# A change to a kernel

A Trainium2 kernel in Tile for eight cores. Each change is traced through the code before it is run; then its result is given, and at the end why.

## The inputs

From the reference program:

~~~python
D_MODEL = 2048
BATCH = 1
SEQ = 256
DEPTH = 1
DIFF_HEADS = 8
DIFF_HEAD_DIM = 64
DIFF_V_DIM = 2 * DIFF_HEAD_DIM
DIFF_WIDTH = DIFF_HEADS * DIFF_V_DIM
SWA_Q_HEADS = 16
SWA_KV_HEADS = 4
SWA_GROUP = SWA_Q_HEADS // SWA_KV_HEADS
SWA_HEAD_DIM = 64
SWA_WIDTH = SWA_Q_HEADS * SWA_HEAD_DIM
SWA_KV_WIDTH = SWA_KV_HEADS * SWA_HEAD_DIM
WINDOW = 128
Q_BLOCK = 128
D_FF = 5504
NORM_EPS = 1e-6
N_BRANCHES = 2
NEG_INF = -1e30
COL_SIZES = (DIFF_WIDTH, DIFF_WIDTH, DIFF_WIDTH, SWA_WIDTH, SWA_KV_WIDTH, SWA_KV_WIDTH, N_BRANCHES * D_MODEL)
IN_COLS = DIFF_WIDTH * 3 + SWA_WIDTH + 2 * SWA_KV_WIDTH + N_BRANCHES * D_MODEL
kernel_name = "hybrid_diffattn_swa_sink_gated_macaron"
_drawn_inputs = setup_float32
def setup_float32(seed: int = 0) -> dict:
    key = jax.random.key(0)
    ks = jax.random.split(key, 20)
    f32 = jnp.float32
    def w(k, shape, fan_in):
        return jax.random.normal(k, shape, f32) * (fan_in ** -0.5)
    def gain(k, dim):
        return 1.0 + 0.02 * jax.random.normal(k, (DEPTH, dim), f32)
    return {
        "x": jax.random.normal(ks[0], (BATCH, SEQ, D_MODEL), f32),
        "ffn1_norm_pre": gain(ks[1], D_MODEL),
        "ffn1_w_in": w(ks[2], (DEPTH, D_MODEL, 2 * D_FF), D_MODEL),
        "ffn1_w_out": w(ks[3], (DEPTH, D_FF, D_MODEL), D_FF),
        "ffn1_norm_post": gain(ks[4], D_MODEL),
        "mix_norm_pre": gain(ks[5], D_MODEL),
        "w_in": w(ks[6], (DEPTH, D_MODEL, IN_COLS), D_MODEL),
        "diff_lambda": 0.1 * jax.random.normal(ks[7], (DEPTH, 4, DIFF_HEAD_DIM), f32),
        "diff_subln": gain(ks[8], DIFF_V_DIM),
        "swa_sinks": 0.5 * jax.random.normal(ks[9], (DEPTH, SWA_Q_HEADS), f32),
        "w_branch_diff": w(ks[10], (DEPTH, DIFF_WIDTH, D_MODEL), DIFF_WIDTH),
        "w_branch_swa": w(ks[11], (DEPTH, SWA_WIDTH, D_MODEL), SWA_WIDTH),
        "w_out": w(ks[12], (DEPTH, D_MODEL, D_MODEL), D_MODEL),
        "mix_norm_post": gain(ks[13], D_MODEL),
        "ffn2_norm_pre": gain(ks[14], D_MODEL),
        "ffn2_w_in": w(ks[15], (DEPTH, D_MODEL, 2 * D_FF), D_MODEL),
        "ffn2_w_out": w(ks[16], (DEPTH, D_FF, D_MODEL), D_FF),
        "ffn2_norm_post": gain(ks[17], D_MODEL),
    }
def setup_float32(seed=0):
    import zlib
    import numpy as np
    out = dict(_drawn_inputs(seed))
    spreads = {}
    factors = {'ffn1_norm_pre': 3.036,
     'ffn1_norm_post': 4.606,
     'diff_subln': 11.218,
     'swa_sinks': 17.708,
     'mix_norm_post': 10.917,
     'ffn2_norm_pre': 18.579,
     'ffn2_norm_post': 117.278}
    for name, (base, spread) in spreads.items():
        noise = np.random.default_rng([zlib.crc32(name.encode()), seed]).standard_normal(out[name].shape)
        drawn = base * np.exp(spread * noise) if base else spread * noise
        out[name] = __import__('jax').numpy.asarray(drawn.astype(out[name].dtype))
    for name, factor in factors.items():
        out[name] = (out[name] * factor).astype(out[name].dtype)
    return out
def setup_inputs():
    return {k: jnp.asarray(v).astype(jnp.bfloat16) for k, v in setup_float32(0).items()}
~~~

## The kernel

This version passes the check below.

~~~python
import math
import numpy as np
import concourse.bass as bass
from concourse import mybir
BF = mybir.dt.bfloat16
F32 = mybir.dt.float32
ACT = mybir.ActivationFunctionType
OP = mybir.AluOpType
AX = mybir.AxisListType
ET = mybir.EngineType
P = 128
NKT = 16
def pos(k):
    return (k % 2) * 8 + k // 2
DFF = 688
NJ = 6
EPS = 1e-6
ALL8 = ("core_a", "core_b", "hbm")
def input_shard_spec():
    return {
        "ffn1_w_out": (None, ALL8, None),
        "ffn2_w_out": (None, ALL8, None),
        "w_branch_diff": (None, None, ALL8),
        "w_branch_swa": (None, None, ALL8),
        "w_out": (None, ALL8, None),
        "swa_sinks": (None, ALL8),
    }
def _bias_table():
    i = np.arange(P)[:, None].astype(np.float64)
    j = np.arange(P)[None, :].astype(np.float64)
    prev, diag = P + i - j, i - j
    out = np.zeros((8, P, 3, 256), np.float32)
    for r in range(8):
        s = 2.0 ** (-8.0 * (r + 1) / 8)
        out[r, :, 0, :128] = -s * prev
        out[r, :, 0, 128:] = np.where(diag >= 0, -s * diag, -1e30)
        for h in range(2):
            s = np.float32(2.0 ** (-8.0 * (2 * r + h + 1) / 16))
            out[r, :, 1 + h, :128] = np.where(prev < 128, -s * prev, -1e30)
            out[r, :, 1 + h, 128:] = np.where(diag >= 0, -s * diag, -1e30)
    return out.reshape(8 * P, 768)
def _consts_bf():
    import ml_dtypes
    c = np.zeros((P, 400), np.float32)
    c[:, 0:128] = np.eye(P)
    c[:, 128:256] = 1.0
    for p in range(P):
        c[p, 256 + p % 16] = 1.0
    e = np.zeros((P, 8, P), np.float32)
    for c_ in range(8):
        for p in range(P):
            e[p, c_, c_ * 16 + p % 16] = 1.0
    return np.concatenate([c[:, :272], e.reshape(P, 1024)], 1).astype(ml_dtypes.bfloat16)
def _own_sel():
    import ml_dtypes
    c = np.zeros((8, P, 16), np.float32)
    for r in range(8):
        for t in range(16):
            c[r, 16 * r + t, t] = 1.0
    return c.reshape(8 * P, 16).astype(ml_dtypes.bfloat16)
def kernel(tc, ins, outs):
    nc = tc.nc
    pid = nc.partition_id()
    out = outs[0]
    bias_d = nc.inline_tensor(_bias_table(), name="bias_tab")
    cbf_d = nc.inline_tensor(_consts_bf(), name="const_bf")
    own_d = nc.inline_tensor(_own_sel(), name="own_sel")
    G8 = [list(range(8))]
    x = ins["x"]
    with (
        tc.sbuf_pool(name="per", bufs=1) as per,
        tc.sbuf_pool(name="wk", bufs=2) as wk,
        tc.psum_pool(name="ps", bufs=1) as ps,
        tc.manual_schedule(engines={ET.PE, ET.Activation, ET.DVE, ET.SP, ET.Pool}),
    ):
        def pa(dtype=F32):
            return ps.tile([P, 512 if dtype == F32 else 1024], dtype, tag="a", bufs=6, name="pa")
        def po(dtype=F32):
            return ps.tile([P, 512 if dtype == F32 else 1024], dtype, tag="o", bufs=2, name="po")
        loads = []
        def ld(out, in_, depth=None):
            d = nc.sync.dma_start(out=out, in_=in_)
            if depth is not None and len(loads) >= depth:
                tc.add_manual_dep(d.ins, loads[-depth].ins.name,
                                  mybir.DependencyInfo(mybir.DependencyClass.Sync, mybir.DependencyReason.DATA),
                                  reason="bounded load queue")
            loads.append(d)
        cbf = per.tile([P, 1296], BF, name="cbf")
        graw = per.tile([80, 128], BF, name="graw")
        xr = [per.tile([P, 2048], BF, name=f"xr{h}") for h in range(2)]
        W1 = [per.tile([P, 2, DFF], BF, name=f"w1_{k}") for k in range(NKT)]
        WR = per.tile([P, NKT, 2, 64], BF, name="wr")
        W2 = [per.tile([P, 2048], BF, name=f"w2_{j}") for j in range(NJ)]
        bias = per.tile([P, 3, 256], F32, name="bias")
        own = per.tile([P, 16], BF, name="own")
        subln = per.tile([P, 128], BF, name="subln")
        lamr = per.tile([P, 256], BF, name="lamr")
        snk = per.tile([P, 2], BF, name="snk")
        WM = [per.tile([P, 4, 1152], BF, name=f"wm{g}") for g in range(4)]
        WO = per.tile([P, 2, 2048], BF, name="wo")
        gains = per.tile([P, 96], F32, name="gains")
        gperm = per.tile([P, 96], F32, name="gperm")
        gpp = per.tile([P, 2, 16], F32, name="gpp")
        gfin = per.tile([P, 256], BF, name="gfin")
        XT = [per.tile([P, NKT, P], BF, name=f"xt{h}") for h in range(2)]
        RB = [per.tile([P, P], F32, name=f"rb{h}") for h in range(2)]
        RR0 = [per.tile([P, 1], F32, name=f"rr{h}") for h in range(2)]
        XRES = [per.tile([P, NKT, 16], F32, name=f"xres{h}") for h in range(2)]
        identf = per.tile([P, P], F32, name="identf")
        onesf = per.tile([P, P], F32, name="onesf")
        modf = per.tile([P, P], F32, name="modf")
        cst = per.tile([P, 4], F32, name="cst")
        KT = per.tile([P, 2, 2, P], BF, name="kt_all")
        QZ = [per.tile([P, 4, P], BF, name=f"qz{h}") for h in range(2)]
        VV = per.tile([P, 2, 192], BF, name="vv")
        GT = [per.tile([P, 4, P], F32, name=f"gt{h}") for h in range(2)]
        RCV = [per.tile([P, 2048], BF, name=f"rcv{h}") for h in range(2)]
        HB = [per.tile([P, 2048], BF, name=f"hb{h}") for h in range(2)]
        OBT = [per.tile([P, 2048], BF, name=f"ob{h}") for h in range(2)]
        RBX = [[per.tile([P, P], F32, name=f"rbx{s}{h}") for h in range(2)] for s in range(2)]
        OB = [t[:].rearrange("p (r f) -> p r f", r=8) for t in OBT]
        FB = HB
        YP = xr
        WB = [XT[i][:].rearrange("p k t -> p (k t)").rearrange("p (r c) -> p r c", r=8) for i in range(2)]
        ident, ones, sel = cbf[:, 0:128], cbf[:, 128:256], cbf[:, 256:272]
        selc = cbf[:, 272:1296].rearrange("p (c m) -> p c m", c=8)
        wz = WO[:, 0, 0:512]
        nc.vector.memset(wz, 0.0)
        def warm(n):
            o = po()
            for _ in range(n):
                nc.tensor.matmul(o[:], wz[:, 0:P], wz, start=True, stop=True)
        nc.scalar.dma_start(out=graw[0:16, :], in_=ins["ffn1_norm_pre"][0, :].rearrange("(k d) -> k d", k=16))
        ld(cbf[:, 0:272], cbf_d[:, 0:272])
        for q in range(2):
            ld(xr[0][:, q * 1024:(q + 1) * 1024], x[0, 0:128, q * 1024:(q + 1) * 1024])
        for i, n in enumerate(["ffn1_norm_post", "mix_norm_pre", "mix_norm_post", "ffn2_norm_pre"]):
            nc.scalar.dma_start(out=graw[16 * i + 16:16 * i + 32, :], in_=ins[n][0, :].rearrange("(k d) -> k d", k=16))
        nc.scalar.preload_act_table_set("natural_log_exp_and_others")
        HT = [per.tile([P, NJ, P], BF, name=f"ht{h}") for h in range(2)]
        nc.gpsimd.memset(WR[:, :, :, 48:64], 0.0)
        nc.gpsimd.memset(W2[5][:, :], 0.0)
        for h in range(2):
            nc.gpsimd.memset(HT[h][:, 5, :], 0.0)
        for h in range(2):
            nc.gpsimd.memset(QZ[h][:].rearrange("p a t -> p (a t)"), 0.0)
        def load_w1(name, depth, mid=None):
            src = ins[name][0].rearrange("k (g c) -> k g c", g=2)
            for k in range(NKT):
                if depth is None:
                    ld(W1[k][:], src[k * P:(k + 1) * P, :, bass.ds(pid * DFF, DFF)])
                else:
                    for g in range(2):
                        ld(W1[k][:, g, :], src[k * P:(k + 1) * P, g, bass.ds(pid * DFF, DFF)], depth)
                if mid and k in mid:
                    mid[k]()
        def pack_rem(k):
            nc.gpsimd.tensor_copy(WR[:, k, :, 0:48], W1[k][:, :, 640:DFF])
        def load_w2(name, depth):
            w = 1024 if depth is None else 512
            for q in range(2048 // w):
                for j in range(NJ):
                    n = min(P, DFF - j * P)
                    cs = slice(q * w, q * w + w)
                    ld(W2[j][:n, cs], ins[name][0, j * P:j * P + n, cs], depth)
        def load_x1():
            ld(xr[1][:], x[0, 128:256, :])
            ld(own[:], own_d[bass.ds(pid * P, P), :])
        load_w1("ffn1_w_in", None, {1: load_x1})
        load_w2("ffn1_w_out", None)
        wi = ins["w_in"][0]
        half = pid // 2
        D, DG, DB = 6, 6, 5
        def load_qkv():
            for g in range(4):
                if g == 2:
                    ld(lamr[:], ins["diff_lambda"].rearrange("o a d -> o (a d)").broadcast_to([P, 256]))
                    ld(snk[:], ins["swa_sinks"][0:1, :].broadcast_to([P, 2]))
                    ld(subln[:], ins["diff_subln"][0:1, :].broadcast_to([P, 128]))
                rows = wi[g * 512:(g + 1) * 512, :].rearrange("(k p) c -> p k c", p=P)
                for k in range(4):
                    n = 4 if g < 2 else 2
                    for s in range(0, 4, n):
                        ld(WM[g][:, k, 128 * s:128 * (s + n)].rearrange("p (s c) -> p s c", s=n),
                           rows[:, k, 1024 * s:1024 * (s + n)].rearrange("p (s c) -> p s c", s=n)[:, :, bass.ds(pid * 128, 128)], 4 if g < 2 else 6)
                for s in range(2):
                    ld(WM[g][:, :, 512 + 64 * s:576 + 64 * s], rows[:, :, bass.ds(half * 64 + (4096 + 256 * s), 64)], D)
        def load_gates():
            for s in range(2):
                for g in range(4):
                    rows = wi[g * 512:(g + 1) * 512, :].rearrange("(k p) c -> p k c", p=P)
                    for k in range(0, 4, 2):
                        ld(WM[g][:, k:k + 2, 640 + 256 * s:896 + 256 * s],
                           rows[:, k:k + 2, bass.ds(pid * 256 + (4608 + 2048 * s), 256)], DG)
        def load_small():
            ld(bias[:].rearrange("p a b -> p (a b)"), bias_d[bass.ds(pid * P, P), :], D)
        def load_branch():
            for i, n in enumerate(["w_branch_diff", "w_branch_swa"]):
                for q in range(4):
                    ld(WB[i][:, 2 * q:2 * q + 2, :], ins[n][0, 256 * q:256 * q + 256, :].rearrange("(k p) c -> p k c", p=P), DB)
            for q in range(4):
                for j in range(2):
                    ld(WO[:, j, q * 512:(q + 1) * 512], ins["w_out"][0, j * P:(j + 1) * P, q * 512:(q + 1) * 512], DB)
        def load_late_small():
            ld(cbf[:, 272:1296], cbf_d[:, 272:1296], D)
            for c in range(8):
                ld(gfin[16 * c:16 * c + 16, :], ins["ffn2_norm_post"][0:1, 256 * c:256 * c + 256].broadcast_to([16, 256]), D)
        load_qkv()
        load_small()
        load_gates()
        GN = {n: i for i, n in enumerate(["pre1", "post1", "prem", "postm", "pre2"])}
        G1 = gains[:, 0:16]
        def gq(n):
            return gperm[:, 16 * GN[n]:16 * GN[n] + 16]
        for i, v in enumerate([EPS, math.log(0.5), math.log(0.8)]):
            nc.vector.memset(cst[:, i:i + 1], v)
        LB = {1.0: 0.0, 0.5: cst[:, 1:2], 0.8: cst[:, 2:3]}
        def rpow(dst, src, n, post):
            nc.scalar.activation(dst, src, ACT.Ln, bias=cst[:, 0:1], scale=1.0 / n)
            nc.scalar.activation(dst, dst, ACT.Exp, bias=LB[post], scale=-0.5)
        def sigm(dst, src):
            nc.vector.tensor_scalar(src, src, -43.0, None, OP.max)
            nc.scalar.activation(dst, src, ACT.Exp, scale=-1.0)
            nc.scalar.activation(dst, dst, ACT.Ln, bias=1.0)
            nc.scalar.activation(dst, dst, ACT.Exp, scale=-1.0)
        warm(7)
        gp = po(BF)
        nc.tensor.transpose(gp[:, 0:16], graw[0:16, :], ident[0:16, 0:16])
        nc.vector.tensor_copy(gains[:, 0:16], gp[:, 0:16])
        def gains_rest():
            gp = po(BF)
            nc.tensor.transpose(gp[:, 0:80], graw[:], ident[0:80, 0:80])
            nc.vector.tensor_copy(gains[:, 16:80], gp[:, 16:80])
            nc.vector.tensor_copy(gperm[:, 0:80].rearrange("p (n j c) -> p n j c", n=5, j=2), gains[:, 0:80].rearrange("p (n c j) -> p n j c", n=5, j=2))
            nc.vector.tensor_tensor(gpp[:, 0, :], gq("post1"), gq("prem"), OP.mult)
            nc.vector.tensor_tensor(gpp[:, 1, :], gq("postm"), gq("pre2"), OP.mult)
        def stage0_t(h):
            for q in range(2):
                tp = po(BF)
                for k in range(8):
                    kk = q * 8 + k
                    nc.tensor.transpose(tp[:, k * P:(k + 1) * P], xr[h][:, kk * P:(kk + 1) * P], ident)
                for q2 in range(2):
                    ks = slice(q * 8 + q2 * 4, q * 8 + q2 * 4 + 4)
                    nc.vector.tensor_tensor(
                        XT[h][:, ks, :], tp[:, q2 * 512:(q2 + 1) * 512].rearrange("p (k t) -> p k t", k=4),
                        G1[:, ks].unsqueeze(2).broadcast_to([P, 4, P]), OP.mult)
        def stage0_ss(h):
            ss = wk.tile([P, 1], F32, name="ss0")
            nc.scalar.activation(WO[:, h, :], xr[h][:], ACT.Square, accum_out=ss[:])
            rpow(RR0[h][:], ss[:], 2048, 1.0)
            return ss
        def stage0_s(h):
            dg = wk.tile([P, P], F32, bufs=1, name="dg")
            nc.vector.tensor_scalar(dg[:], identf[:], RR0[h][:], None, OP.mult)
            rp = po()
            nc.tensor.matmul(rp[:, 0:128], onesf[:], dg[:], start=True, stop=True)
            nc.scalar.copy(RB[h][:], rp[:, 0:128])
            op_ = po()
            for k in range(NKT):
                nc.tensor.matmul(op_[:, pos(k) * 16:(pos(k) + 1) * 16], xr[h][:, k * P:(k + 1) * P], own[:], start=True, stop=True)
            nc.scalar.copy(XRES[h][:].rearrange("p k t -> p (k t)"), op_[:, 0:256])
        class FfnIn:
            def __init__(self, h, xsrc):
                self.x = xsrc
                self.hT = HT[h]
                self.b = [pa() for _ in range(3)]
            def k(self, k):
                for t in range(10):
                    nc.tensor.matmul(
                        self.b[t // 4][:, (t % 4) * P:(t % 4 + 1) * P], W1[k][:, t % 2, (t // 2) * P:(t // 2 + 1) * P], self.x(k),
                        start=(k == 0 and t % 4 == 0), stop=(k == NKT - 1), skip_group_check=True)
            def rem(self):
                for k in range(NKT):
                    nc.tensor.matmul(self.b[2][:, 2 * P:3 * P], WR[:, k].rearrange("p g c -> p (g c)"), self.x(k),
                                     start=False, stop=(k == NKT - 1), skip_group_check=True)
            def silu(self, rb):
                hT = self.hT
                parts = []
                for b in range(2):
                    v = self.b[b][:].rearrange("p (j g t) -> p j g t", j=2, g=2)
                    parts.append((v[:, :, 0, :], v[:, :, 1, :], hT[:, 2 * b:2 * b + 2, :], P, 2))
                v = self.b[2][:].rearrange("p (j t) -> p j t", j=4)
                parts.append((v[:, 0:1, :], v[:, 1:2, :], hT[:, 4:5, :], P, 1))
                parts.append((v[0:48, 2:3, :], v[64:112, 2:3, :], hT[0:48, 5:6, :], 48, 1))
                def fin(i, g1, th):
                    gg, uu, hh, n, c = parts[i]
                    nc.vector.tensor_tensor(th[:n], th[:n], g1[:n], OP.mult)
                    nc.vector.tensor_tensor(hh, uu, th[:n], OP.mult)
                prev = None
                gs = wk.tile([P, 4, P], F32, tag="k2a", bufs=1, name="gs")
                ts = wk.tile([P, 4, P], F32, tag="k2b", bufs=1, name="ts")
                for i, (gg, uu, hh, n, c) in enumerate(parts):
                    if i < 2:
                        g1, th = gs[:, 2 * i:2 * i + 2, :], ts[:, 2 * i:2 * i + 2, :]
                    else:
                        g1 = wk.tile([P, c, P], F32, tag=f"g1{i}", bufs=1, name="g1")
                        th = wk.tile([P, c, P], F32, tag=f"th{i}", bufs=1, name="th")
                    nc.vector.tensor_tensor(g1[:n], gg, rb[:n, :].unsqueeze(1).broadcast_to([n, c, P]), OP.mult)
                    sigm(th[:n], g1[:n])
                    if prev:
                        fin(*prev)
                    prev = (i, g1, th)
                    yield
                fin(*prev)
                yield
        with tc.collective(replica_groups=G8, shared_outs=[t[:] for t in [*RCV, *HB, *OBT, *RBX[0], *RBX[1]]], sems=26) as cc:
            sems = list(cc.sems)
            def send(dst, src, **kw):
                s = sems.pop(0)
                inc = cc.remote_dma_broadcast_einops(dst, src, remote_sem=s, **kw)
                cc.wait_inc(s, inc, acquire=[dst])
            def project(h, lhs, rhs, nk, rr, alloc):
                yp = YP[h]
                sc = rr if rr is not None else 1.0
                for c in range(8):
                    cs = slice(c * 256, c * 256 + 256)
                    o = alloc()
                    for j in range(nk):
                        nc.tensor.matmul(o[:, 0:256], lhs(j), rhs(j)[:, cs], start=(j == 0), stop=(j == nk - 1))
                        if j < nk - 1:
                            yield
                    if c % 2 == 0:
                        nc.vector.tensor_scalar(yp[:, cs], o[:, 0:256], sc, None, OP.mult)
                    else:
                        nc.scalar.mul(yp[:, cs], o[:, 0:256], sc)
                    if c in (3, 7):
                        hs = slice((c - 3) * 256, (c + 1) * 256)
                        send(RCV[h][:, hs], yp[:, hs], rearrange="R (S p) f -> S (R p) f")
                    yield
            def ffn_out(h, hT, rr):
                return project(h, lambda j: hT[:, j, :], lambda j: W2[j][:, :], NJ, rr, pa)
            def colsum(src):
                sq = wk.tile([P, 256], BF, tag="sq", name="sq")
                nc.scalar.activation(sq[:], src, ACT.Square)
                return sq
            def colsum_mm(sq):
                sp = po()
                for k in range(NKT):
                    nc.tensor.matmul(sp[:, 0:16], ones, sq[:, k * 16:(k + 1) * 16], start=(k == 0), stop=(k == NKT - 1))
                return sp
            def b16(v):
                return v.unsqueeze(1).broadcast_to([P, NKT, 16])
            def bk(v):
                return v.unsqueeze(2).broadcast_to([P, NKT, 16])
            RRX = {}
            def chain(s, h, post, pre, scale):
                rcv = RCV[h]
                xgp = wk.tile([P, NKT, 16], F32, tag="xgp", name="xgp")
                nc.gpsimd.tensor_tensor(xgp[:], XRES[h][:], bk(gq(pre)), OP.mult)
                q3 = wk.tile([P, NKT, 3, 16], BF, tag="q3", bufs=1, name="q3")
                nc.gpsimd.tensor_tensor(q3[:, :, 2, :], XRES[h][:], XRES[h][:], OP.mult)
                yield
                yt = po()
                for k in range(NKT):
                    nc.tensor.matmul(yt[:, pos(k) * 16:(pos(k) + 1) * 16], rcv[:, k * P:(k + 1) * P], sel, start=True, stop=True)
                y3 = yt[:, 0:256].rearrange("p (k t) -> p k t", k=NKT)
                sq = colsum(yt[:, 0:256])
                yg = wk.tile([P, NKT, 16], F32, tag="yg", bufs=1, name="yg")
                nc.vector.tensor_tensor(yg[:], y3, bk(gpp[:, s, :]), OP.mult)
                yx = wk.tile([P, NKT, 16], F32, tag="yx", bufs=1, name="yx")
                nc.vector.tensor_tensor(yx[:], y3, bk(gq(post)), OP.mult)
                nc.scalar.activation(q3[:, :, 1, :], yx[:], ACT.Square)
                nc.vector.tensor_tensor(q3[:, :, 0, :], yx[:], XRES[h][:], OP.mult)
                yield
                sp = colsum_mm(sq)
                r = wk.tile([P, 16], F32, tag="r", name="r")
                rpow(r[:], sp[:, 0:16], 2048, scale)
                nc.vector.tensor_tensor(yg[:], yg[:], b16(r[:]), OP.mult)
                hn = wk.tile([P, NKT, 16], BF, tag="hn", name="hn")
                nc.vector.tensor_tensor(hn[:], yg[:], xgp[:], OP.add)
                send(HB[h][:].rearrange("p (r f) -> p r f", r=8), hn[:].rearrange("p k t -> p (k t)"), repeat="R p f -> S p R f")
                yield
                s3 = po()
                for k in range(NKT):
                    nc.tensor.matmul(s3[:, 0:48], ones, q3[:, k].rearrange("p a t -> p (a t)"), start=(k == 0), stop=(k == NKT - 1))
                u = wk.tile([P, 16], F32, tag="u", name="u")
                nc.vector.tensor_tensor(u[:], s3[:, 16:32], r[:], OP.mult)
                nc.vector.scalar_tensor_tensor(u[:], s3[:, 0:16], 2.0, u[:], OP.mult, OP.add)
                nc.vector.tensor_tensor(u[:], u[:], r[:], OP.mult)
                nc.vector.tensor_tensor(u[:], u[:], s3[:, 32:48], OP.add)
                nc.vector.tensor_scalar(u[:], u[:], 0.0, None, OP.max)
                r2 = wk.tile([P, 16], F32, tag="r2", name="r2")
                rpow(r2[:], u[:], 2048, 1.0)
                send(RBX[s][h][:].rearrange("p (r f) -> p r f", r=8), r2[:], repeat="R p f -> S p R f")
                nc.gpsimd.tensor_tensor(yx[:], yx[:], b16(r[:]), OP.mult)
                nc.gpsimd.tensor_tensor(XRES[h][:], yx[:], XRES[h][:], OP.add)
                yield
                rp = po()
                nc.tensor.matmul(rp[:, 0:1], RBX[s][h][0:1, :], onesf[0:1, 0:1], start=True, stop=True)
                rr = wk.tile([P, 2], F32, tag=f"rrx{s}", name="rr")
                nc.scalar.copy(rr[:, 0:1], rp[:, 0:1])
                nc.scalar.mul(rr[:, 1:2], rp[:, 0:1], 0.125)
                RRX[s, h] = rr
                yield
            def final_res(h):
                xt = pa()
                for j in range(2):
                    nc.tensor.transpose(xt[:, j * P:(j + 1) * P], XRES[h][:, j * 8:(j + 1) * 8, :].rearrange("p k t -> p (k t)"), identf[:])
                xf = wk.tile([P, NKT, 16], F32, tag="xgp", name="xf")
                nc.scalar.copy(xf[:].rearrange("p k t -> p (k t)"), xt[:, 0:256])
                return xf
            def final_norm(h, xf):
                rcv = RCV[h]
                yt = pa()
                for c in range(8):
                    nc.tensor.matmul(yt[:, 0:256], selc[:, c, :], rcv[:, c * 256:(c + 1) * 256], start=(c == 0), stop=(c == 7))
                jq = wk.tile([P, 256], BF, tag="sq", name="jq")
                sf = wk.tile([P, 1], F32, tag="sf", name="sf")
                RRX["sq", h] = nc.scalar.activation(jq[:], yt[:, 0:256], ACT.Square, accum_out=sf[:])
                yg = wk.tile([P, 256], F32, tag="yg", bufs=1, name="ygf")
                nc.vector.tensor_tensor(yg[:], yt[:, 0:256], gfin[:], OP.mult)
                yield
                sp = pa()
                nc.tensor.matmul(sp[:, 0:1], modf[:], sf[:], start=True, stop=True)
                r = wk.tile([P, 1], F32, tag="rf", name="rf")
                rpow(r[:], sp[:, 0:1], 2048, 0.5)
                xff = xf[:].rearrange("p k t -> p (k t)")
                xo = wk.tile([P, 256], BF, tag="xo", name="xo")
                nc.vector.scalar_tensor_tensor(xo[:], yg[:], r[:], xff, OP.mult, OP.add)
                for q in range(2):
                    send(FB[h][:, q * 1024:(q + 1) * 1024], xo[64 * q:64 * q + 64, :], repeat="R (c t) f -> S (R t) (c f)", sizes={"c": 4})
                    if h == 1:
                        store(1, q)
                yield
            def store(h, q, after=None):
                cs = slice(q * 1024, q * 1024 + 1024)
                d = nc.sync.dma_start(out=out[0, h * P:(h + 1) * P, cs], in_=FB[h][:, cs])
                if after is not None:
                    tc.add_manual_dep(d.ins, after.ins.name,
                                      mybir.DependencyInfo(mybir.DependencyClass.Sync, mybir.DependencyReason.DATA),
                                      reason="store behind the last exchange")
            def hsrc(h):
                return lambda k: HB[h][:].rearrange("p (r f) -> p r f", r=8)[:, :, pos(k) * 16:(pos(k) + 1) * 16]
            def wm(k):
                return WM[k // 4][:, k % 4, :]
            def mix_unit(o, col, h):
                hs = hsrc(h)
                for k in range(NKT):
                    nc.tensor.matmul(o, wm(k)[:, col:col + P], hs(k), start=(k == 0), stop=(k == NKT - 1))
                    if k == 7:
                        yield
            QV = {}
            def qkv_k(h):
                hs = hsrc(h)
                kk, qq, v = pa(), pa(), pa()
                QV[h] = kk
                cols = [(kk, 0, 128), (qq, 0, 0), (kk, P, 512), (qq, P, 384), (v, 0, 256)]
                for k in range(NKT):
                    for t, o, c in cols:
                        nc.tensor.matmul(t[:, o:o + P], wm(k)[:, c:c + P], hs(k), start=(k == 0 and o == 0), stop=(k == NKT - 1), skip_group_check=True)
                    if k < NKT - 1:
                        yield
                vt = wk.tile([P, 2, P], BF, tag="vt", name="vt")
                QV[h, 3] = vt
                for c in range(4):
                    ps_ = slice(64 * (c % 2), 64 * (c % 2) + 64)
                    nc.scalar.copy(QZ[h][ps_, c, :], qq[ps_, (c // 2) * P:(c // 2 + 1) * P])
                nc.scalar.copy(vt[:, 0, :], v[:, 0:128])
                yield
            def k_evac(h):
                kk = QV[h]
                rb = RBX[0][h]
                nc.vector.tensor_tensor(KT[:, 0, h, :], kk[:, 0:P], rb[:], OP.mult)
                nc.vector.tensor_tensor(KT[0:64, 1, h, :], kk[0:64, P:2 * P], rb[0:64, :], OP.mult)
                nc.vector.tensor_tensor(KT[64:128, 1, h, :], kk[0:64, P:2 * P], rb[0:64, :], OP.mult)
                nc.vector.tensor_copy(QV[h, 3][64:128, 1, :], kk[64:128, P:2 * P])
            def v_tr(h):
                vt = QV[h, 3]
                vp = po(BF)
                nc.tensor.transpose(vp[:, 0:P], vt[:, 0, :], ident)
                nc.tensor.transpose(vp[:, P:P + 64], vt[64:128, 1, :], ident[64:128, 64:128])
                nc.scalar.mul(VV[:, h, :], vp[:, 0:192], RRX[0, h][:, 0:1])
            GP = {}
            def gates(h):
                for q in range(2):
                    g = pa()
                    GP[h, q] = g
                    for i in range(2):
                        yield from mix_unit(g[:, i * P:(i + 1) * P], 640 + (2 * q + i) * P, h)
                        yield
            def g_mul(h, q):
                rbb = RBX[0][h][:].unsqueeze(1).broadcast_to([P, 2, P])
                gt = GT[h][:, 2 * q:2 * q + 2, :]
                nc.vector.tensor_tensor(gt, GP[h, q][:, 0:2 * P].rearrange("p (a t) -> p a t", a=2), rbb, OP.mult)
                nc.vector.tensor_scalar(gt, gt, -43.0, None, OP.max)
            def g_sig(h):
                gt = [GT[h][:, 2 * q:2 * q + 2, :] for q in range(2)]
                for f, kw in ((ACT.Exp, dict(scale=-1.0)), (ACT.Ln, dict(bias=1.0)), (ACT.Exp, dict(scale=-1.0))):
                    for t in gt:
                        nc.scalar.activation(t, t, f, **kw)
            def attention(h):
                W = P * (h + 1)
                nb = h + 1
                bs = slice(256 - W, 256)
                pp = wk.tile([P, 4, 256], BF, tag="k2a", bufs=1, name="pp")
                den = wk.tile([P, 4], F32, tag="den", name="den")
                nm = wk.tile([P, 4], F32, tag="nm", name="nm")
                for br in range(2):
                    s = pa()
                    s3 = s[:, 0:2 * W].rearrange("p (c k) -> p c k", c=2)
                    kk = KT[:, br, 0:nb, :].rearrange("p b t -> p (b t)")
                    for c in range(2):
                        nc.tensor.matmul(s3[:, c, :], QZ[h][:, 2 * br + c, :], kk, start=True, stop=True)
                    sb = wk.tile([P, 2, 256], F32, tag="sb", name="sb")
                    bb = bias[:, 0:1, bs].broadcast_to([P, 2, W]) if br == 0 else bias[:, 1:3, bs]
                    nc.vector.scalar_tensor_tensor(sb[:, :, 0:W], s3, RRX[0, h][:, 1:2], bb, OP.mult, OP.add)
                    nmb = nm[:, 2 * br:2 * br + 2]
                    nc.vector.tensor_reduce(nmb, sb[:, :, 0:W], axis=AX.X, op=OP.max, negate=True)
                    if br == 1:
                        nc.vector.tensor_tensor(nmb, nmb, nsnk[:], OP.min)
                        es = wk.tile([P, 2], F32, tag="es", name="es")
                        nc.vector.tensor_tensor(es[:], snkf[:], nm[:, 2:4], OP.add)
                    for c in range(2):
                        i = 2 * br + c
                        nc.scalar.activation(pp[:, i, 0:W], sb[:, c, 0:W], ACT.Exp, bias=nm[:, i:i + 1], accum_out=den[:, i:i + 1])
                    if br == 1:
                        nc.scalar.activation(es[:], es[:], ACT.Exp)
                    yield
                tp = [None, None]
                aT = wk.tile([P, 8, P], BF, tag="k2b", bufs=1, name="aT")
                n = 2 * nb * P
                for br in range(2):
                    tp = pa(BF)
                    for c in range(2):
                        for b in range(nb):
                            o = (c * nb + b) * P
                            nc.tensor.transpose(tp[:, o:o + P], pp[:, 2 * br + c, b * P:(b + 1) * P], ident)
                    dst = aT[:, 2 * br * nb:2 * (br + 1) * nb, :].rearrange("p a t -> p (a t)")
                    if br == 0:
                        nc.vector.tensor_copy(dst, tp[:, 0:n])
                    else:
                        nc.scalar.copy(dst, tp[:, 0:n])
                    yield
                nc.vector.tensor_tensor(den[:, 2:4], den[:, 2:4], es[:], OP.add)
                rec = wk.tile([P, 4], F32, tag="rec", name="rec")
                nc.vector.reciprocal(rec[:], den[:])
                nc.vector.tensor_tensor(rec[:, 1:2], rec[:, 1:2], nlam[:], OP.mult)
                o = po()
                for c in range(4):
                    lo, hi, vs = ((0, 128, slice(0, 128)), (128, 256, slice(0, 128)), (256, 320, slice(128, 192)), (320, 384, slice(128, 192)))[c]
                    for b in range(nb):
                        nc.tensor.matmul(o[:, lo:hi], aT[:, c * nb + b, :], VV[:, b, vs], start=(b == 0), stop=(b == nb - 1))
                t1 = wk.tile([P, P], F32, tag="t1", bufs=1, name="t1")
                nc.scalar.mul(t1[:], o[:, 128:256], rec[:, 1:2])
                od = wk.tile([P, P], F32, tag="od", bufs=1, name="od")
                nc.vector.scalar_tensor_tensor(od[:], o[:, 0:128], rec[:, 0:1], t1[:], OP.mult, OP.add)
                jk = wk.tile([P, P], F32, tag="jk", bufs=1, name="jk")
                so = wk.tile([P, 1], F32, tag="so", name="so")
                nc.scalar.activation(jk[:], od[:], ACT.Square, accum_out=so[:])
                ro = wk.tile([P, 1], F32, tag="ro", name="ro")
                rpow(ro[:], so[:], 128, 0.8)
                on = wk.tile([P, 256], BF, tag="on", name="on")
                for c in range(2):
                    nc.vector.tensor_scalar(on[:, 128 + 64 * c:192 + 64 * c], o[:, 256 + 64 * c:320 + 64 * c], rec[:, 2 + c:3 + c], None, OP.mult)
                nc.vector.scalar_tensor_tensor(on[:, 0:128], od[:], ro[:], subln[:], OP.mult, OP.mult)
                yield
                tq = po(BF)
                for c in range(2):
                    nc.tensor.transpose(tq[:, c * P:(c + 1) * P], on[:, c * P:(c + 1) * P], ident)
                oT = wk.tile([P, 256], BF, tag="oT", name="oT")
                nc.vector.tensor_copy(oT[:], tq[:, 0:256])
                send(OB[h], oT[:], repeat="R p f -> S p R f")
                yield
            ZT = {}
            def branch(h, alloc):
                b = alloc()
                for br in range(2):
                    for m in range(2):
                        i = 2 * br + m
                        for r in range(8):
                            nc.tensor.matmul(b[:, i * P:(i + 1) * P], WB[br][:, r, m * P:(m + 1) * P],
                                             OB[h][:, r, br * P:(br + 1) * P], start=(r == 0), stop=(r == 7))
                zz = wk.tile([P, 2, 256], F32, tag="sb", name="zz")
                nc.vector.tensor_tensor(zz[:].rearrange("p a t -> p (a t)"), b[:], GT[h][:].rearrange("p a t -> p (a t)"), OP.mult)
                zT = wk.tile([P, 2, P], BF, tag="zT", name="zT")
                nc.vector.tensor_tensor(zT[:].rearrange("p a t -> p (a t)"), zz[:, 0, :], zz[:, 1, :], OP.add)
                ZT[h] = zT
            def w_out(h, alloc):
                return project(h, lambda j: ZT[h][:, j, :], lambda j: WO[:, j, :], 2, None, alloc)
            def drain(g):
                for _ in g:
                    pass
            def adv(g, n=1):
                for _ in range(n):
                    next(g)
            stage0_t(0)
            nc.vector.tensor_copy(identf[:], ident)
            nc.vector.tensor_copy(onesf[:], ones)
            stage0_ss(0)
            fa = FfnIn(0, lambda k: XT[0][:, k, :])
            fb = FfnIn(1, lambda k: XT[1][:, k, :])
            for k in range(NKT):
                pack_rem(k)
            for k in range(10):
                fa.k(k)
                if k == 1:
                    stage0_t(1)
                    stage0_ss(1)
                if k == 6:
                    stage0_s(0)
                if k == 7:
                    gains_rest()
                if k == 9:
                    stage0_s(1)
                if k >= 2:
                    fb.k(k - 2)
            for k in range(10, NKT):
                fa.k(k)
            fa.rem()
            drain(fa.silu(RB[0]))
            for k in range(8, NKT):
                fb.k(k)
            fb.rem()
            load_branch()
            load_w1("ffn2_w_in", 4)
            oA = ffn_out(0, fa.hT, RR0[0][:])
            sB = fb.silu(RB[1])
            adv(sB, 2)
            adv(oA, 12)
            adv(sB, 1)
            adv(oA, 12)
            adv(sB, 2)
            adv(oA, 24)
            cA = chain(0, 0, "post1", "prem", 0.5)
            next(cA)
            lamf = per.tile([P, 2, 64], F32, name="lamf")
            lv = lamr[:].rearrange("p (a b d) -> p a b d", a=2, b=2)
            lam2 = per.tile([P, 2], F32, name="lam2")
            lame = per.tile([P, 2], F32, name="lame")
            nlam = per.tile([P, 1], F32, name="nlam")
            snkf = per.tile([P, 2], F32, name="snkf")
            nsnk = per.tile([P, 2], F32, name="nsnk")
            def small_consts():
                nc.vector.tensor_tensor(lamf[:], lv[:, :, 0, :], lv[:, :, 1, :], OP.mult)
                nc.vector.tensor_reduce(lam2[:], lamf[:], axis=AX.X, op=OP.add)
                nc.scalar.activation(lame[:], lam2[:], ACT.Exp)
                nc.vector.scalar_tensor_tensor(nlam[:], lame[:, 1:2], -0.2, lame[:, 0:1], OP.add, OP.subtract)
                nc.vector.tensor_copy(snkf[:], snk[:])
                nc.vector.tensor_scalar(nsnk[:], snk[:], -1.0, None, OP.mult)
                nc.vector.tensor_copy(modf[:].rearrange("p (c t) -> p c t", c=8), sel.unsqueeze(1).broadcast_to([P, 8, 16]))
            def run(seq):
                for w in seq.split():
                    n, _, c = w.partition("*")
                    for _ in range(int(c or 1)):
                        st = STEP[n]
                        if callable(st):
                            st()
                        else:
                            next(st)
            oB = ffn_out(1, fb.hT, RR0[1][:])
            cB = chain(0, 1, "post1", "prem", 0.5)
            cA1 = chain(1, 0, "postm", "pre2", 1.0)
            cB1 = chain(1, 1, "postm", "pre2", 1.0)
            def tail_loads():
                load_w2("ffn2_w_out", DB)
                load_late_small()
            F = {}
            def fstep(h):
                if h not in F:
                    F[h] = [FfnIn(h, hsrc(h)), 0]
                f = F[h]
                f[0].k(f[1])
                if h == 0:
                    pack_rem(f[1])
                f[1] += 1
            STEP = dict(
                oB=oB, cA=cA, cB=cB, cA1=cA1, cB1=cB1, W2=tail_loads, consts=small_consts,
                qA=qkv_k(0), qB=qkv_k(1), aA=attention(0), aB=attention(1), gA=gates(0), gB=gates(1),
                kA=lambda: k_evac(0), kB=lambda: k_evac(1),
                vA=lambda: v_tr(0), vB=lambda: v_tr(1),
                mA0=lambda: g_mul(0, 0), mA1=lambda: g_mul(0, 1), mB0=lambda: g_mul(1, 0), mB1=lambda: g_mul(1, 1),
                eA=lambda: g_sig(0), eB=lambda: g_sig(1),
                brA=lambda: branch(0, pa), brB=lambda: branch(1, po),
                wA=w_out(0, pa), wB=w_out(1, po),
                fa=lambda: fstep(0), fb=lambda: fstep(1),
            )
            run("""
                oB*17 cA oB*5 cA oB*3 cA oB*23 W2 cB
                qA*6 consts qA*4 cB qA*2 cB qA*4 cA
                kA aA aA qB cB qB*2 aA vA qB*2 aA qB*2 aA qB*5 aA qB*4 cB
                kB aB aB gA*4 mA0 aB vB gA*3 aB gA mA1 eA brA gB*2 aB
                wA*16 gB*1 aB gB*3 cA1 cA1 gB*2 cA1 mB0 mB1 eB
                brB cA1 wB*8 fa wB*4 fa wB*4 cB1
                fa*3 cA1 fa*4 cB1 fa cB1 fa*4 cB1 fb*2 fa*2 cB1
            """)
            fa, fb, nb = F[0][0], F[1][0], F[1][1]
            fa.rem()
            drain(fa.silu(RBX[1][0]))
            for k in range(nb, NKT):
                fb.k(k)
            fb.rem()
            oA = ffn_out(0, fa.hT, RRX[1, 0][:, 0:1])
            sB = fb.silu(RBX[1][1])
            adv(sB, 2)
            adv(oA, 12)
            adv(sB, 1)
            adv(oA, 12)
            adv(sB, 2)
            drain(oA)
            xf0 = final_res(0)
            xf1 = final_res(1)
            oB = ffn_out(1, fb.hT, RRX[1, 1][:, 0:1])
            nA = final_norm(0, xf0)
            nB = final_norm(1, xf1)
            adv(oB, 20)
            next(nA)
            adv(oB, 10)
            next(nA)
            drain(oB)
            next(nB)
            store(0, 0, RRX["sq", 1])
            store(0, 1, RRX["sq", 1])
            next(nB)
~~~

## The check

Each version is built for the chip and then run in the instruction-level simulator with its race detector on. The run must end, and the outputs must be finite and agree with the reference within bounds. A version can fail by a data race, a semaphore race, a deadlock, NaN or inf, wrong values, a read of memory that it has not written, or a refusal by the build. The simulator fills memory that was never written with NaN and refuses most reads of bytes that still belong to an earlier tile. Tile gives a tile its slot at its first write; tiles of one tag take their slots in the order in which the code first writes them, while other ready work may be reordered; a deadlock over slots is found when the kernel is built.

## Change 1, to the kernel above

~~~diff
--- before.py
+++ after.py
@@ -25,20 +25,21 @@
         "w_out": (None, ALL8, None),
         "swa_sinks": (None, ALL8),
     }
-def _bias_table():
-    i = np.arange(P)[:, None].astype(np.float64)
-    j = np.arange(P)[None, :].astype(np.float64)
+def _dist_table():
+    import ml_dtypes
+    i = np.arange(P)[:, None]
+    j = np.arange(P)[None, :]
     prev, diag = P + i - j, i - j
-    out = np.zeros((8, P, 3, 256), np.float32)
+    far = 1e30
+    own = np.where(diag >= 0, diag, far)
+    return np.concatenate([prev, own, np.where(prev < 128, prev, far), own], 1).astype(ml_dtypes.bfloat16)
+def _slopes():
+    out = np.zeros((8, 4), np.float32)
     for r in range(8):
-        s = 2.0 ** (-8.0 * (r + 1) / 8)
-        out[r, :, 0, :128] = -s * prev
-        out[r, :, 0, 128:] = np.where(diag >= 0, -s * diag, -1e30)
+        out[r, 0] = -(2.0 ** (-8.0 * (r + 1) / 8))
         for h in range(2):
-            s = np.float32(2.0 ** (-8.0 * (2 * r + h + 1) / 16))
-            out[r, :, 1 + h, :128] = np.where(prev < 128, -s * prev, -1e30)
-            out[r, :, 1 + h, 128:] = np.where(diag >= 0, -s * diag, -1e30)
-    return out.reshape(8 * P, 768)
+            out[r, 1 + h] = -np.float32(2.0 ** (-8.0 * (2 * r + h + 1) / 16))
+    return out
 def _consts_bf():
     import ml_dtypes
     c = np.zeros((P, 400), np.float32)
@@ -62,7 +63,8 @@
     nc = tc.nc
     pid = nc.partition_id()
     out = outs[0]
-    bias_d = nc.inline_tensor(_bias_table(), name="bias_tab")
+    dist_d = nc.inline_tensor(_dist_table(), name="dist_tab")
+    slope_d = nc.inline_tensor(_slopes(), name="slope_tab")
     cbf_d = nc.inline_tensor(_consts_bf(), name="const_bf")
     own_d = nc.inline_tensor(_own_sel(), name="own_sel")
     G8 = [list(range(8))]
@@ -93,6 +95,8 @@
         W2 = [per.tile([P, 2048], BF, name=f"w2_{j}") for j in range(NJ)]
         bias = per.tile([P, 3, 256], F32, name="bias")
         own = per.tile([P, 16], BF, name="own")
+        dist = per.tile([P, 2, 256], BF, name="dist")
+        slopes = per.tile([P, 4], F32, name="slopes")
         subln = per.tile([P, 128], BF, name="subln")
         lamr = per.tile([P, 256], BF, name="lamr")
         snk = per.tile([P, 2], BF, name="snk")
@@ -171,18 +175,22 @@
         wi = ins["w_in"][0]
         half = pid // 2
         D, DG, DB = 6, 6, 5
+        def load_small():
+            ld(slopes[:], slope_d[bass.ds(pid, 1), :].broadcast_to([P, 4]))
+            ld(dist[:].rearrange("p a b -> p (a b)"), dist_d[:, :])
         def load_qkv():
             for g in range(4):
                 if g == 2:
+                    load_small()
                     ld(lamr[:], ins["diff_lambda"].rearrange("o a d -> o (a d)").broadcast_to([P, 256]))
                     ld(snk[:], ins["swa_sinks"][0:1, :].broadcast_to([P, 2]))
                     ld(subln[:], ins["diff_subln"][0:1, :].broadcast_to([P, 128]))
                 rows = wi[g * 512:(g + 1) * 512, :].rearrange("(k p) c -> p k c", p=P)
                 for k in range(4):
-                    n = 4 if g < 2 else 2
+                    n = 4 if g < 3 else 2
                     for s in range(0, 4, n):
                         ld(WM[g][:, k, 128 * s:128 * (s + n)].rearrange("p (s c) -> p s c", s=n),
-                           rows[:, k, 1024 * s:1024 * (s + n)].rearrange("p (s c) -> p s c", s=n)[:, :, bass.ds(pid * 128, 128)], 4 if g < 2 else 6)
+                           rows[:, k, 1024 * s:1024 * (s + n)].rearrange("p (s c) -> p s c", s=n)[:, :, bass.ds(pid * 128, 128)], 4 if g < 3 else 6)
                 for s in range(2):
                     ld(WM[g][:, :, 512 + 64 * s:576 + 64 * s], rows[:, :, bass.ds(half * 64 + (4096 + 256 * s), 64)], D)
         def load_gates():
@@ -192,8 +200,6 @@
                     for k in range(0, 4, 2):
                         ld(WM[g][:, k:k + 2, 640 + 256 * s:896 + 256 * s],
                            rows[:, k:k + 2, bass.ds(pid * 256 + (4608 + 2048 * s), 256)], DG)
-        def load_small():
-            ld(bias[:].rearrange("p a b -> p (a b)"), bias_d[bass.ds(pid * P, P), :], D)
         def load_branch():
             for i, n in enumerate(["w_branch_diff", "w_branch_swa"]):
                 for q in range(4):
@@ -206,7 +212,6 @@
             for c in range(8):
                 ld(gfin[16 * c:16 * c + 16, :], ins["ffn2_norm_post"][0:1, 256 * c:256 * c + 256].broadcast_to([16, 256]), D)
         load_qkv()
-        load_small()
         load_gates()
         GN = {n: i for i, n in enumerate(["pre1", "post1", "prem", "postm", "pre2"])}
         G1 = gains[:, 0:16]
@@ -484,11 +489,14 @@
                 gt = GT[h][:, 2 * q:2 * q + 2, :]
                 nc.vector.tensor_tensor(gt, GP[h, q][:, 0:2 * P].rearrange("p (a t) -> p a t", a=2), rbb, OP.mult)
                 nc.vector.tensor_scalar(gt, gt, -43.0, None, OP.max)
-            def g_sig(h):
-                gt = [GT[h][:, 2 * q:2 * q + 2, :] for q in range(2)]
-                for f, kw in ((ACT.Exp, dict(scale=-1.0)), (ACT.Ln, dict(bias=1.0)), (ACT.Exp, dict(scale=-1.0))):
-                    for t in gt:
-                        nc.scalar.activation(t, t, f, **kw)
+            def g_sig(h, order):
+                f = ((ACT.Exp, dict(scale=-1.0)), (ACT.Ln, dict(bias=1.0)), (ACT.Exp, dict(scale=-1.0)))
+                n = [0, 0]
+                for q in order:
+                    gt = GT[h][:, 2 * q:2 * q + 2, :]
+                    nc.scalar.activation(gt, gt, f[n[q]][0], **f[n[q]][1])
+                    n[q] += 1
+                    yield
             def attention(h):
                 W = P * (h + 1)
                 nb = h + 1
@@ -632,6 +640,8 @@
             snkf = per.tile([P, 2], F32, name="snkf")
             nsnk = per.tile([P, 2], F32, name="nsnk")
             def small_consts():
+                for i in range(3):
+                    nc.gpsimd.tensor_scalar(bias[:, i, :], dist[:, min(i, 1), :], slopes[:, i:i + 1], None, OP.mult)
                 nc.vector.tensor_tensor(lamf[:], lv[:, :, 0, :], lv[:, :, 1, :], OP.mult)
                 nc.vector.tensor_reduce(lam2[:], lamf[:], axis=AX.X, op=OP.add)
                 nc.scalar.activation(lame[:], lam2[:], ACT.Exp)
@@ -670,19 +680,19 @@
                 kA=lambda: k_evac(0), kB=lambda: k_evac(1),
                 vA=lambda: v_tr(0), vB=lambda: v_tr(1),
                 mA0=lambda: g_mul(0, 0), mA1=lambda: g_mul(0, 1), mB0=lambda: g_mul(1, 0), mB1=lambda: g_mul(1, 1),
-                eA=lambda: g_sig(0), eB=lambda: g_sig(1),
+                eA=g_sig(0, (0, 1, 0, 1, 0, 1)), eB=g_sig(1, (0, 0, 0, 1, 1, 1)),
                 brA=lambda: branch(0, pa), brB=lambda: branch(1, po),
-                wA=w_out(0, pa), wB=w_out(1, po),
+                wA=w_out(0, pa), wB=w_out(1, pa),
                 fa=lambda: fstep(0), fb=lambda: fstep(1),
             )
             run("""
                 oB*17 cA oB*5 cA oB*3 cA oB*23 W2 cB
-                qA*6 consts qA*4 cB qA*2 cB qA*4 cA
+                consts qA*10 cB qA*2 cB qA*4 cA
                 kA aA aA qB cB qB*2 aA vA qB*2 aA qB*2 aA qB*5 aA qB*4 cB
-                kB aB aB gA*4 mA0 aB vB gA*3 aB gA mA1 eA brA gB*2 aB
-                wA*16 gB*1 aB gB*3 cA1 cA1 gB*2 cA1 mB0 mB1 eB
-                brB cA1 wB*8 fa wB*4 fa wB*4 cB1
-                fa*3 cA1 fa*4 cB1 fa cB1 fa*4 cB1 fb*2 fa*2 cB1
+                kB aB aB gA*4 mA0 aB vB gA*3 eA aB gA mA1 eA*5 brA gB*4 mB0
+                wA*4 eB wA*4 eB wA*4 eB wA*4 aB gB*4 mB1 aB cA1 cA1 eB cA1 eB*2 cA1
+                brB fa*2 wB*4 fa wB*4 fa wB*4 fa wB*4 cB1 fa
+                cA1 fa*3 cB1 fa cB1 fa*2 cB1 fa*4 fb*2 cB1
             """)
             fa, fb, nb = F[0][0], F[1][0], F[1][1]
             fa.rem()
~~~

### Trace

1. The hunks in order.
- `_bias_table` becomes `_dist_table` (bf16 [128, 512]) and `_slopes` (f32 [8, 4]).
- `dist_d` and `slope_d` replace `bias_d`.
- Two new `per` tiles: `dist` [P,2,256] BF and `slopes` [P,4] F32. `bias` stays.
- `load_small` now loads these two, without depth, inside `load_qkv` at `g == 2`. For g=2, `n` becomes 4 and the depth 4. The old `load_small` and its call go.
- `g_sig` becomes a generator driven by `order`.
- `small_consts` gains three `nc.gpsimd.tensor_scalar` writes of `bias`.
- `STEP`: `eA` and `eB` become generators; `wB` allocates from `pa` (tag "a", 6 banks) instead of `po`.
- The `run` string is rearranged.

2. Is the new bias equal to the old? `prev` is 1..255 and `diag` up to 127; bf16 holds integers to 256 exactly. `far = 1e30` is finite in bf16. The row layout is prev, own, windowed prev, own, so `dist[:,0,:]` serves the diff branch and `dist[:,1,:]` both SWA heads through `min(i, 1)`. `slopes[:, i]` is -s for i=0, and -s of heads 2r and 2r+1 for i=1,2. Unmasked values match in fp32. Masked ones become -s·1e30, at the smallest s of 2^-8 about -3.9e27; each row keeps its diagonal entry, so Exp gives 0 there. Values hold.

3. Who writes the operands first? `ld(slopes[:], slope_d[bass.ds(pid, 1), :].broadcast_to([P, 4]))` fills all 128 partitions, as each core needs one row. `ld(dist..., dist_d[:, :])` moves [128,512] to [128,512]. Both are traced before `small_consts`. The Pool operation has SBUF operands only, bf16 input, a [P,1] fp32 scalar and an fp32 output; the Trainium skill bars GpSimd from PSUM, and none is touched. Each of the three writes reads and writes its own partitions, so no other Q7 core's bytes are involved. All three slices of `bias` are written before `aA`, whose `bb` reads them on VectorE; Tile orders that RAW.

4. The loads: at g=2 with n=4, `rows[:, k, 0:4096]` is viewed as s=4 of 1024 and the destination is columns 0..511 of `WM[2][:, k]`. That is the same coverage as two n=2 loads. `loads[-depth]` always names an older load, so no cycle arises. `load_small` is now defined above `load_qkv`.

5. SBUF space. The total must be formed in bytes per partition, with small tiles rounded to 32.
- `per` before the change: cbf 2592, graw 256, xr 8192, W1 44032, WR 4096, W2 24576, bias 3072, own/subln/lamr/snk 832, WM 36864, WO 8192: subtotal 132704.
- gains/gperm/gpp/gfin 1408, XT 8192, RB 1024, RR0 64, XRES 2048, three f32 squares 1536, cst 32, KT 1024, QZ 2048, VV 768, GT 4096: 154944.
- RCV, HB, OBT 24576, RBX 2048, HT 3072, lamf and five small tiles 672: 185312.
- `wk`: ss0 64, dg 512, k2a and k2b 4096, g1/th 2048, sq 1024, xgp 2048, q3 1536, yg 1024, yx 1024, r 128, hn 1024, u and r2 256, rrx 128, sf and rf 128, xo 1024, vt 1024, den and nm 128, sb 4096, es and rec 128, t1/od/jk 1536, so and ro 128, on and oT 2048, zT 1024: 26176.
- Sum 211488. The change adds 1024 + 32, giving 212544. The SBUF page of the Trainium skill leaves about 208 KiB, or 212992. It fits with a few hundred bytes spare. Any reservation not printed would eat into that, so this is tight but not over.

6. Generator trips.
- qA: 10+2+4 = 16, against 15 inner yields plus one.
- gA: 4+3+1 = 8; gB: 4+4 = 8; two q, two units, two yields each.
- aB: 2+1+1+1+1 = 6, equal to two scores, two transposes, one output, one send.
- wA: four times 4 = 16; wB the same, equal to 8·2.
- eA: 1+5 = 6; eB: 1+1+1+1+2 = 6.
- cA1: 4 on line five and 1 on line seven; cB1: 1 and 4. Each chain yields five times.
- fa: 2+1+1+1+1 = 6, then 3+1+2+4 = 10: 16. fb: 2, and `range(nb, NKT)` does the rest.
No StopIteration, and nothing is left half done.

7. Is a gate used before its write? `eA` follows `mA0`; its first entry is q=0. The remaining (1,0,1,0,1) follow `mA1`. `brA` comes after `eA*5`. For h=1 the first three `eB` are all q=0, after `mB0`; the last three are q=1, after `mB1` and before `brB`. The function index `n[q]` counts Exp, Ln, Exp per q. Correct.

8. PSUM slots. Could moving `wB` to `pa` starve tag "a"? During `gB*4 mB0` one gate bank is live, released by `mB0` before `wA`. `gB*4 mB1` repeats that, with `wA` already finished. `fa*2` then holds three banks. Each `wB` chunk holds one, evacuated in the chunk's last step, so at most four. `fb*2` comes after `wB` is done: 3+3 = 6, exactly the bufs. The next "a" tile is `ffn_out`'s, after `fa.silu` has read the first three. In the attention part, qB's three banks plus one of `aA` make four. Tag "o" tiles are each read within the step that writes them, so two suffice.

9. `wk` tags with one buffer. `q3`: cA1 reads it in step 4 on line five; cB1 writes it on line six. `yx` and `yg`: last cA1 use is step 4, and cB1 step 2 is on line seven. `k2b` (`aT` of aB) now lives longer, to aB step 5 amid `wA`; the next writer is `fa.silu`, later. `k2a` is released at aB step 4. `sb`: aB's two tiles are consumed within steps 1 and 2 before `zz`.

10. Shared buffers between cores. Does cA1's write of remote HB[0] beat a peer's gate reads? cA1 step 2 needs RCV[0] from every core; that send needs `zT`, which needs GT[0], which needs that core's gates(0) matmuls. The same chain covers HB[1] through `brB`. Remote RCV[1] is overwritten by wB only after `brB` has taken OB[1] from all peers, and each peer's OB[1] follows its cB read of RCV[1]. `fa` reads HB[0] after cA1 step 3. Sends number 12+8+2+4 = 26, equal to `sems=26`, in the same order on every core.

11. Moving `consts` before qA: its VectorE and ScalarE operations wait only for `lamr`, `snk`, `cbf`, and the Pool ones for `dist` and `slopes`. Those loads wait only on older work, so in-order queues do not close a loop.

12. Weighing. No fault was found in ordering, counts, slots or values. The riskiest new access is the Pool write of `bias`, closed by the two `ld` lines and the placement of `consts` ahead of `aA`. The remaining doubt is the margin of a few hundred bytes, a possible build refusal. The forecast is a pass.

Verdict before the run: it passes the check (chance of passing: 84 in 100).

### Result

The version passed the check.

## Why change 1 passed

A near version deadlocked:

~~~text
concourse.bass_interp.DeadlockException: Deadlock detected!
Tile pa_2480 (needed by I-2481, InstMatmult from kernel.py::329) is waiting for a slot of tag 'a4' of pool 'ps' (bufs=1); all of that tag's slots are held by pa_2233.
If the tiles on a line above must be live at the same time, raise bufs= for their tag or give some of them another tag.
Core 0, ins I-2482, InstMatmult from kernel.py::329 deadlocked waiting for instruction I-2481, InstMatmult from kernel.py::329 to start in instruction I-2482
Core 0, ins I-2483, InstMatmult from kernel.py::329 deadlocked waiting for instruction I-2482, InstMatmult from kernel.py::329 to start in instruction I-2483
[cut]
~~~

From that version to this one (the hunks that bear on the fault; one other is left out):

~~~diff
--- before.py
+++ after.py
@@ -76,10 +76,6 @@
         tc.manual_schedule(engines={ET.PE, ET.Activation, ET.DVE, ET.SP, ET.Pool}),
     ):
-        turn = [0]
-        def pa(dtype=F32, bank=None):
-            if bank is None:
-                bank = turn[0]
-                turn[0] = (bank + 1) % 6
-            return ps.tile([P, 512 if dtype == F32 else 1024], dtype, tag=f"a{bank}", bufs=1, name="pa")
+        def pa(dtype=F32):
+            return ps.tile([P, 512 if dtype == F32 else 1024], dtype, tag="a", bufs=6, name="pa")
         def po(dtype=F32):
             return ps.tile([P, 512 if dtype == F32 else 1024], dtype, tag="o", bufs=2, name="po")
@@ -271,8 +267,8 @@
             nc.scalar.copy(XRES[h][:].rearrange("p k t -> p (k t)"), op_[:, 0:256])
         class FfnIn:
-            def __init__(self, h, xsrc, bank):
+            def __init__(self, h, xsrc):
                 self.x = xsrc
                 self.hT = HT[h]
-                self.b = [pa(bank=bank + i) for i in range(3)]
+                self.b = [pa() for _ in range(3)]
             def k(self, k):
                 for t in range(10):
@@ -576,7 +572,4 @@
                 yield
             ZT = {}
-            def pw():
-                turn[0] = 3 + (turn[0] - 2) % 3 if turn[0] >= 3 else 3
-                return pa(bank=turn[0])
             def branch(h, alloc):
                 b = alloc()
@@ -676,5 +669,5 @@
             def fstep(h):
                 if h not in F:
-                    F[h] = [FfnIn(h, hsrc(h), 3 * h), 0]
+                    F[h] = [FfnIn(h, hsrc(h)), 0]
                 f = F[h]
                 f[0].k(f[1])
@@ -690,5 +683,5 @@
                 eA=g_sig(0, (0, 1, 0, 1, 0, 1)), eB=g_sig(1, (0, 0, 0, 1, 1, 1)),
                 brA=lambda: branch(0, pa), brB=lambda: branch(1, po),
-                wA=w_out(0, pa), wB=w_out(1, pw),
+                wA=w_out(0, pa), wB=w_out(1, pa),
                 fa=lambda: fstep(0), fb=lambda: fstep(1),
             )
~~~

Tag "a" was the tight place: `wB=w_out(1, pa)` joins the six banks in which `fa` and `fb` hold three tiles each. What keeps it right is `tag="a", bufs=6`. When `drain(fa.silu(RBX[1][0]))` has read its three, `oA` takes freed slots whatever their numbers.

The near version fixed the bank per tile with `tag=f"a{bank}"`, bufs=1. Traced by hand, `turn[0]` is 1 after the second gate tile of `gB`; `pw` then gives `wB` banks 3, 4, 5, 3, 4, 5, 3, 4 and leaves the counter at 4. `fb` holds a3 to a5. The first `pa()` of the second `oA` therefore asks for a4, `fb.b[1]`, although a0 to a2 are free.

`adv(sB, 2)` issues only `fin(0)`; `fin(1)`, which reads `uu` from that bank, comes with the next `adv(sB, 1)`. The first chunk's `nc.vector.tensor_scalar(yp[:, cs], ...)` stands before it on VectorE, whose written order `tc.manual_schedule` keeps. The matmul waits for the bank, the evacuation for the matmul, `fin(1)` for the evacuation.

The message names tag 'a4', pa_2480 and holder pa_2233; by the trace above these are the first `oA` chunk and `fb.b[1]`, and three matmuls in a row from one line fit the six of an `ffn_out` chunk, not the two of a `w_out` chunk. The deciding rule, a tile waits for a slot of its own tag, comes from the message.

On a chip. No chip run of this version is shown, and a pass in the simulator leaves that open.

The trace in hindsight. The forecast was right. Step 8 decided it: it counts 3+3 = 6 and puts the next "a" tile after `fa.silu`.

Step 8, "Tag "o" tiles are each read within the step that writes them", is false for `warm`, whose `po()` tile is never read. Step 9, "to aB step 5 amid `wA`", is false: `wA*4` four times makes all sixteen steps before that `aB`; the `k2b` order still holds. Step 9 also lists `sb` among the tags with one buffer; it has the two of `wk`, as step 5 counts, and its order holds too.

The SBUF sum recounts to 212544 against about 208 KiB, a few hundred bytes spare; the build's acceptance settles that doubt. No step rested on left-out lines.

To carry over. When PSUM tiles move to another tag or a fixed bank, carry the bank counter to the next user and check that the holder's last read is issued before any evacuation that waits on that bank on the same engine.
